# A change to a kernel

A Trainium2 kernel in raw Bass. Each change is traced through the code before it is run; then its result is given, and at the end why.

## The inputs

From the reference program:

~~~python
D_MODEL = 2048
BATCH = 1
SEQ = 256
DEPTH = 2
GRID_W = 64
HEAD_DIM = 128
A_HEADS = 8
A_KV_HEADS = 2
B_HEADS = 4
B_Q_LORA = 512
B_KV_LORA = 256
B_NOPE = 128
B_ROPE = 64
B_V = 128
C_HEADS = 4
WIN_ROWS = 8
WIN_COLS = 16
D_MIX = A_HEADS * HEAD_DIM + B_HEADS * B_V + C_HEADS * HEAD_DIM
Q_BLOCK = 128
ROPE_THETA = 10000.0
NORM_EPS = 1e-6
IN_SPLITS = (
    A_HEADS * HEAD_DIM,
    A_KV_HEADS * HEAD_DIM,
    A_KV_HEADS * HEAD_DIM,
    A_HEADS * HEAD_DIM,
    B_Q_LORA,
    B_KV_LORA,
    B_ROPE,
    B_HEADS * B_V,
    C_HEADS * HEAD_DIM,
    C_HEADS * HEAD_DIM,
    C_HEADS * HEAD_DIM,
    C_HEADS * HEAD_DIM,
)
D_IN = sum(IN_SPLITS)
DEPTH_2 = 1
MIX_WIDTH = D_MODEL
NSA_HEAD_DIM = 64
NSA_HEADS = (MIX_WIDTH // 2) // NSA_HEAD_DIM
NSA_KV_HEADS = max(1, NSA_HEADS // 4)
NSA_GROUP = NSA_HEADS // NSA_KV_HEADS
NSA_WIDTH = NSA_HEADS * NSA_HEAD_DIM
NSA_KV_WIDTH = NSA_KV_HEADS * NSA_HEAD_DIM
CMP_LEN = 32
CMP_STRIDE = 16
CMP_HIDDEN = 128
EPS = 1e-6
def setup_inputs(seed=0):
    out = dict(first_inputs(seed))
    for name, value in second_inputs(seed + 1).items():
        if name != "x":
            out[name + "_2"] = value
    return out
def setup_inputs(seed=0):
    import zlib
    import numpy as np
    out = dict(_drawn_inputs(seed))
    spreads = {}
    factors = {'b_q_norm': 2.673,
     'b_ada_2': 7.85,
     'g_norm_mix_2': 8.0,
     'g_norm_ffn_2': 26.553,
     'g_norm_final_2': 8.058,
     'cmp_pe_k_2': 8.0,
     'cmp_pe_v_2': 43.693,
     'cmp_k_w1_2': 3.299,
     'cmp_k_w2_2': 3.147,
     'g_nsa_out_2': 64.0,
     'g_ret_out_2': 8.0,
     'peer_u_2': 2.669}
    for name, (base, spread) in spreads.items():
        noise = np.random.default_rng([zlib.crc32(name.encode()), seed]).standard_normal(out[name].shape)
        drawn = base * np.exp(spread * noise) if base else spread * noise
        out[name] = __import__('jax').numpy.asarray(drawn.astype(out[name].dtype))
    for name, factor in factors.items():
        out[name] = (out[name] * factor).astype(out[name].dtype)
    return out
~~~

## The kernel

This version passes the check below. Parts that the changes do not touch are left out, as marked.

~~~python
from contextlib import ExitStack
import numpy as np
import concourse.bass as bass
from concourse import mybir
# ... lines 5 to 11 stand in the diff
AX = mybir.AxisListType.X
SEQ, DM = 256, 2048
T = SEQ // P
KD = DM // P
LAYERS = 2
HD = 128
GRID = 64
EPS = 1e-6
MASKED = -1e30
NSA_HEADS, NSA_D = 16, 64
CMP_LEN, CMP_STRIDE = 32, 16
NCMP = (SEQ - CMP_LEN) // CMP_STRIDE + 1
RET_HEADS = 8
PEER_HEADS, KEYS, TOPK = 8, 128, 16
PAIRS = PEER_HEADS * TOPK
MODS = 6
R = 4
UNIT = 2048
TM_G, FM_G, LAT_G, WO_G = 6, 6, 1, 4
LAYER_G = TM_G + FM_G + LAT_G + WO_G
TM2_G, FM2_G, CMP_G, WQ_G = 3, 10, 1, 4
G_TM2 = LAYERS * LAYER_G
G_FM2 = G_TM2 + TM2_G
G_CMP = G_FM2 + FM2_G
G_WO2 = G_CMP + CMP_G
G_WQ = G_WO2 + WO_G
G_EXP = G_WQ + WQ_G
PARTS = 4
PART = KEYS // PARTS
PART_G = PART // R
EXPERT_ORDER = ("U0", "U1", "V0", "U2", "V1", "U3", "V2", "V3")
G_OF = {name: G_EXP + i * PART_G for i, name in enumerate(EXPERT_ORDER)}
HALVED = "V2"
PASS_G = PART_G // 2
GROUPS = G_EXP + len(EXPERT_ORDER) * PART_G
BATCH = 8
assert SEQ // BATCH == PART
ADA_UNIT = DM // 2
ADA_UNITS = MODS * KD * 2
ADA_TM, ADA_FM, ADA_WO = 20, 20, 16
ADA_LAYER = ADA_TM + ADA_FM + ADA_WO
ADA_TM2, ADA_FM2, ADA_WO2 = 24, 40, 16
A_TM2 = LAYERS * ADA_LAYER
A_FM2 = A_TM2 + ADA_TM2
A_WO2 = A_FM2 + ADA_FM2
assert A_WO2 + ADA_WO2 == ADA_UNITS
MOD_CUTS = (0, A_TM2 // 2, A_WO2 // 2, ADA_UNITS // 2)
A_Q, A_K, A_V, B_CQ, C_V, B_CKV, B_KR, TM_W = 0, 1024, 1280, 1536, 2048, 2560, 2816, 3072
QK_HEADS = 10
ROUNDS = 8
TM_END = B_KR + 64 - (TM_G - 1) * 512
GATE_CHUNKS = 16
C_Q, C_K, FM_C = 16, 20, 24
V_S, V_W, V_R, TM2_W = 0, 256, 512, 1536
NQ, KC, VC, KS, KW, RQ, RK, RG, FM2_C = 0, 8, 10, 12, 14, 16, 24, 32, 40
NGATE = 3 * NSA_HEADS
SMALL = {}
_at = 0
for _name, _n in (("ident", P), ("one", 1), ("pow", 32), ("g_pre", 4 * KD), ("b_qn", 2 * 4), ("b_kvn", 2 * 2),
                  ("b_ada", MODS * KD), ("iota", P)):
    SMALL[_name] = (_at, _n)
    _at += _n
SMALL_W = _at
CONST1 = {}
_at = 0
for _name, _n in (("cos", T * 128), ("sin", T * 128), ("cos_b", T * 64), ("sin_b", T * 64),
                  ("g_qk", LAYERS * 2 * 128), ("nbr", SEQ)):
    CONST1[_name] = (_at, _n)
    _at += _n
CONST1_W = _at
CONST2 = {}
_at = 0
for _name, _n in (("dist", 3 * P), ("cmp_bias", NSA_HEADS * T * NCMP), ("w_gate", KD * NGATE), ("row_ok", T),
                  ("w2k", P), ("w2v", NSA_D), ("pe", 2 * CMP_LEN), ("g_nsa", 8), ("g_ret", 8)):
    CONST2[_name] = (_at, _n)
    _at += _n
CONST2_W = _at
DECAY_W = RET_HEADS * 3 * P
SLOPES = np.exp2(-8.0 * (np.arange(NSA_HEADS, dtype=np.float32) + 1.0) / NSA_HEADS).astype(np.float32)
def nsa_chunk(h):
    g, r = h // 4, h % 4
    return (g // 2) * 4 + r, g % 2
def blocks(unit, cols):
    if cols == 512:
        return unit
    return unit.rearrange("p (k c) -> p k c", c=512)[:, :, 0:cols]
FM_SLOTS = FM_G * R
FM_MODS = [()] * 8 + [(a,) for a in range(8)] + [(8 + 2 * a, 9 + 2 * a) for a in range(4)] + [(16 + a,) for a in range(4)]
assert len(FM_MODS) == FM_SLOTS and sum(map(len, FM_MODS)) == ADA_FM
class Steps:
    def __init__(self, eng, sem):
        self.eng, self.sem, self.base, self.n = eng, sem, 0, 0
    def region(self, base):
        self.base, self.n = base, 0
    def __call__(self, ins):
        ins.then_inc(self.sem, 1)
        self.n += 1
    def done(self):
        self.eng.wait_ge(self.sem, self.base + self.n)
DVE_STEPS, POOL_STEPS = 58, 8
HH = 4672
# ... lines 113 to 119 stand in the diff
    def sb(name, shape, dt=F32):
        return ctx.enter_context(nc.sbuf_tensor(name, shape, dt))
    def sem(name):
        return ctx.enter_context(nc.semaphore(name))
    with ctx:
        X = sb("X", [P, T, DM])
        ring = sb("ring", [P, R, UNIT])
        aring = sb("aring", [P, 2, ADA_UNIT])
        SM = sb("SM", [P, SMALL_W])
        mod = sb("mod", [P, MODS * KD])
        mod_parts = sb("mod_parts", [P, ADA_UNITS])
        gsc = sb("gsc", [P, 2, KD])
        stat = sb("stat", [P, 384])
        with ExitStack() as before_experts:
            BIG = before_experts.enter_context(nc.sbuf_tensor("BIG", [P, 2 * PART * SEQ + ACTS], F32))
        pairs = []
# ... lines 136 to 148 stand in the diff
        hh, hl = hhl[:, :, 0, :], hhl[:, :, 1, :]
        wh, wl = sb("wh", [P, 2, UNIT], F32R), sb("wl", [P, 2, UNIT], F32R)
        act_e = [sb("act0", [P, PART, SEQ]), sb("act1", [P, PART, SEQ])]
        ps = ctx.enter_context(nc.psum_tensor("ps", [P, 8, 512], F32))
        def area(at, *dims, buf=BIG):
            n = int(np.prod(dims))
            v = buf[:, at:at + n]
            if len(dims) == 1:
                return v
            names = "abcd"[:len(dims)]
            spec = "p (" + " ".join(names) + ") -> p " + " ".join(names)
            return v.rearrange(spec, **dict(zip(names, dims)))
        def small_of(name, *dims):
            at, n = SMALL[name]
            return area(at, *(dims or (n,)), buf=SM)
        ident, one, power = small_of("ident"), small_of("one"), small_of("pow")
        g_pre = small_of("g_pre", 4, KD)
        g_cq, g_ckv = small_of("b_qn", 2, 4), small_of("b_kvn", 2, 2)
        Xn = area(ACTS, T, DM)
        hT = area(ACTS + 6144, KD, SEQ)
        Y = area(ACTS, T, DM)
        crow = area(256, 2, ADA_UNIT)
        PT = area(ACTS, T, TM_W)
        PF = area(ACTS + 6144, FM_C, SEQ)
        OT = PF[:, 0:KD, :]
        ROT, C1 = ACTS + 12288, ACTS + 14848
        rot1, rot2 = area(ROT, QK_HEADS, HD), area(ROT + 1280, QK_HEADS, HD)
        junk = [area(ROT + 1280, 512), area(ROT, 512)]
        krot = area(0, 2, T, 64)
        qkT = area(WH, QK_HEADS, SEQ)
        cqT, ckvT = area(WH + 2560, 4, SEQ), area(WH + 3584, 2, SEQ)
        qnT, qpT = area(WL, 4, SEQ), area(WL + 1024, 4, SEQ)
        knT, kpT = area(WL + 2048, 4, SEQ), area(WL + 3072, SEQ)
        prob = [area(HH + 1024 * i, 2, T, SEQ) for i in range(2)]
        probT = [area(HH + 2048 + 1024 * i, 2, T, SEQ) for i in range(2)]
        nbias = area(HH + 4096, 4, T, SEQ)
        vB = area(HH + 6144, T, 512)
        qpe, qpe2 = area(HH + 7168, T, 4, 64), area(HH + 7680, T, 4, 64)
        gpost = area(ACTS + 6144 + KD * SEQ, DM)
        lsquares = area(ROT, T, 512)
        def c1(name, *dims):
            at, n = CONST1[name]
            return area(C1 + at, *(dims or (n,)))
        PT2 = area(ACTS, T, TM2_W)
        PF2 = area(ACTS + 3072, FM2_C, SEQ)
        C2 = ACTS + 13312
        KCZ = C2 + CONST2_W
        kcz = area(KCZ, 4, 16)
        hid = area(KCZ + 64, 2, 64)
        vcmp = area(KCZ + 192, 4, NSA_D)
        cprob = area(KCZ + 448, T * NSA_HEADS, NCMP)
        OT2 = [PF2[:, NQ:NQ + 8, :], PF2[:, RG:RG + 8, :]]
        decay3 = [area(256 + DM, 4, 3 * P), area(WL + 1536, 4, 3 * P)]
        cprobT = area(HH, T * NSA_HEADS, P)
        nprob = [area(HH, 4, 3 * P), area(HH + 1536, 4, 3 * P)]
        ntmp = area(HH + 3072, T, 4, NSA_D)
        cmp_in = [area(HH + 4096, 4, CMP_LEN, NCMP), area(HH + 6016, 4, CMP_LEN, NCMP)]
        yret = area(HH + 4096, T * RET_HEADS, HD)
        kz = area(WH, 2, 4, SEQ)
        square = area(WH, 2048)
        onsa = area(WH + 2048, T * NSA_HEADS, NSA_D)
        nprobT = area(WL, 4, 3 * P)
        def c2(name, *dims):
            at, n = CONST2[name]
            return area(C2 + at, *(dims or (n,)))
        flat = [act_e[i][:, :, :].rearrange("p a b -> p (a b)") for i in range(2)]
        table = area(2 * SEQ * 2, 2304)
        side = aring[:, :, :].rearrange("p a b -> p (a b)")
        qP = area(0, 16, SEQ, buf=flat[0])
        score = area(0, T, 16, KEYS, buf=flat[1])
        cand = area(4096, PEER_HEADS, TOPK, TOPK, buf=flat[1])
        match = area(6144, PEER_HEADS, TOPK, TOPK, buf=flat[1])
        half_v = area(0, 16, TOPK, buf=table)
        half_i = area(256, 16, TOPK, buf=table).bitcast(U32)
        half_f = area(512, 16, TOPK, buf=table)
        top_v = area(768, PEER_HEADS, TOPK, buf=table)
        pick = area(896, PEER_HEADS, TOPK, buf=table).bitcast(U32)
        pick_i = area(1024, PEER_HEADS, TOPK, buf=table).bitcast(U32)
        pick_j = area(1152, PEER_HEADS, TOPK, buf=table).bitcast(U32)
        pick_fi = area(1280, PEER_HEADS, TOPK, buf=table)
        pick_fj = area(1408, PEER_HEADS, TOPK, buf=table)
        route = area(1536, 3, T, PAIRS, buf=table)
        gsum = [area(76, PART, BATCH, buf=stat), area(0, PART, BATCH, buf=spare)]
        gate_left = area(0, SEQ, buf=spare)
        keyT = area(0, 16, KEYS, buf=side)
# ... lines 234 to 294 left out
        hot_step, sum_step, hot_done, g_full, g_used = sem("hot_step"), sem("sum_step"), sem("hot_done"), sem("g_full"), sem("g_used")
# ... lines 296 to 327 left out
        def _(pe):
# ... lines 329 to 651 left out
            def batch(n, b, bank):
                pe.wait_ge(hot_done, n + 1)
                for j in range(BATCH):
                    at = (j % 4) * TOKEN_COLS
                    last = mm(ps[:, bank + j // 4, at:at + GATE_PARTS * PART], hot1[:, b, j, :],
                              hot2[:, b, :, j, :], start=True, stop=True)
# ... lines 658 to 680 left out
            def down_quarter(q):
                pe.wait_ge(g_used, (q + 1) * PART)
# ... lines 683 to 705 left out
            def down_halves(q):
                pe.wait_ge(g_used, (q + 1) * PART)
                pe.wait_ge(fm_free, N_U + PARTS * PART + R)
                for p in range(2):
                    g0, n0 = G_OF[HALVED] + p * PASS_G, (q + 1) * PART + p * PASS_G * R
                    if p:
                        pe.wait_ge(g_used, n0)
# ... lines 713 to 748 left out
        def _(act):
# ... lines 750 to 970 left out
            def down_halves(q):
                for p in range(2):
# ... lines 973 to 980 left out
                    else:
                        high(G_OF["V3"], 0)
                        act.wait_ge(g_used, PARTS * PART)
# ... lines 984 to 990 left out
            def up_quarter(q):
# ... lines 992 to 1027 left out
                elif q == PARTS - 1:
                    act.wait_ge(g_used, q * PART)
                    high_pair(g + 1, 0, 0)
                else:
                    high(g + 1, 0)
                    act.wait_ge(g_used, q * PART)
# ... lines 1034 to 1151 left out
        def _(dve):
            v = nc.vector
            st = Steps(dve, dve_step)
            tt, ts, stt = v.tensor_tensor, v.tensor_scalar, v.scalar_tensor_tensor
            def normed(i):
                dve.wait_ge(prs_done, i + 1)
                for block in range(4):
                    cols = slice(block * 512, (block + 1) * 512)
                    for t in range(T):
                        ts(Xn[:, t, cols], X[:, t, cols], rstd2[:, t:t + 1], None, ALU.mult).then_inc(xn_done, 1)
            def prenorm(i, use, scale, shift, first=0):
                normed(i)
                def shifted(part):
                    b = 2 * part
                    dve.wait_ge(ht_full, 8 * i + (b + 1))
                    for kk in range(2):
                        k = 2 * b + kk
                        o, src = hT[:, k, :], ps[:, (b + first) % 8, kk * SEQ:(kk + 1) * SEQ]
                        ts(o, src, scale(k), shift(k), ALU.mult, ALU.add).then_inc(ht_dve, 1)
# ... lines 1171 to 1180 left out
            def low_part(src, use, part):
                k = slice(4 * part, 4 * part + 4)
                dve.wait_ge(hh_done, use * 4 + (part + 1))
                tt(hl[:, k, :], src, hh[:, k, :].bitcast(F32), ALU.subtract).then_inc(hl_done, 1)
# ... lines 1185 to 1189 left out
            def low(g, c, cols=512):
                dve.wait_ge(hi_done, g * R + (c + 1))
                return tt(blocks(wl[:, c % 2, :], cols), blocks(ring[:, c, :], cols), blocks(wh[:, c % 2, :].bitcast(F32), cols),
                          ALU.subtract)
# ... lines 1194 to 1198 left out
            def modulation(first, j):
# ... lines 1200 to 1202 left out
                stt(w, w, 1.0, crow[:, h, :], ALU.mult, ALU.mult,
# ... lines 1204 to 1234 left out
            with dve.Fori(0, LAYERS) as l:
# ... lines 1236 to 1241 left out
                for b in range(8):
                    dve.wait_ge(nh_done, l * 8 + (b + 1))
                    for k in (2 * b, 2 * b + 1):
                        ins = stt(hl[:, k, :], ps[:, b, (k % 2) * SEQ:(k % 2 + 1) * SEQ], gcol[:, k:k + 1],
                                  hh[:, k, :].bitcast(F32), ALU.mult, ALU.subtract)
# ... lines 1247 to 1260 left out
                def squares_of(t):
# ... lines 1262 to 1265 left out
                    st(stt(junk[t], cq, 1.0, cq, ALU.mult, ALU.mult, accum_out=ssq[:, 20 + t:21 + t]))
                    st.done()
                    st(stt(junk[t][:, 0:256], ckv, 1.0, ckv, ALU.mult, ALU.mult, accum_out=ssq[:, 22 + t:23 + t]))
                    st(v.tensor_reduce(ssq[:, 10 * t:10 * t + 10], sq, AX, ALU.add))
                    st.done()
                def latents():
                    for t in range(T):
                        for at, n, j in ((B_CQ, 512, 20), (B_CKV, 256, 22)):
                            st(ts(PT[:, t, at:at + n], PT[:, t, at:at + n], rsq[:, j + t:j + t + 1], None, ALU.mult))
# ... lines 1275 to 1316 left out
                for k in range(6):
                    dve.wait_ge(tr_full, 8 * l + (6 + k // 2))
                    o = cqT[:, k, :] if k < 4 else ckvT[:, k - 4, :]
                    ts(o, ps[:, 5 + k // 2, (k % 2) * SEQ:(k % 2 + 1) * SEQ], glat[:, k:k + 1], None,
                       ALU.mult).then_inc(lt_done, 1)
                def maxima(j):
# ... lines 1323 to 1327 left out
                    if i == 3:
                        dve.wait_ge(bias_masked, l + 1)
                        dve.wait_ge(t_full, ROUNDS * l + (j - 1))
                        stt(prob[buf].rearrange("p h t k -> p (h t k)"), pair.rearrange("p h k -> p (h k)"), HD ** -0.5,
# ... lines 1332 to 1336 left out
                    ts(nb[:, buf, 0:4], mx[:, buf, 0:4], -scale, None, ALU.mult).then_inc(nb_done, 1)
# ... lines 1338 to 1398 left out
                stt(X[:, 0, :], Y[:, 0, :], rstd2[:, 0:1], X[:, 0, :], ALU.mult, ALU.add).then_inc(x_done, 1)
                for half in range(2):
                    w = slice(half * (DM // 2), (half + 1) * (DM // 2))
                    stt(X[:, 1, w], Y[:, 1, w], rstd2[:, 1:2], X[:, 1, w], ALU.mult, ALU.add).then_inc(x_done if half else x_half, 1)
# ... lines 1403 to 1407 left out
            def scales(a, j):
                stt(gsc[:, a, :], mod[:, j * KD:(j + 1) * KD], 1.0, g_pre[:, LAYERS + a, :], ALU.add, ALU.mult).then_inc(gsc_done, 1)
# ... lines 1410 to 1461 left out
            st(stt(cp, ps[:, 7, 0:T * NSA_HEADS * NCMP], NSA_D ** -0.5, c2("cmp_bias"), ALU.mult, ALU.add))
# ... lines 1463 to 1465 left out
            tt(cprob, cprob, cmx.unsqueeze(2).to_broadcast([P, 32, NCMP]), ALU.subtract).then_inc(cs_done, 1)
# ... lines 1467 to 1473 left out
            for t in range(T):
                cols = slice(t * NSA_HEADS, (t + 1) * NSA_HEADS)
                st(stt(cw[:, cols], cmx[:, cols], c2("row_ok")[:, t:t + 1], gwv[:, t, :, 0], ALU.mult, ALU.mult))
# ... lines 1477 to 1485 left out
            def nmax(i):
# ... lines 1487 to 1491 left out
                for r in range(4):
                    st(stt(buf[:, r, :], dist, float(-SLOPES[4 * g + r] * NSA_D ** 0.5), ps[:, r, 0:3 * P], ALU.mult, ALU.add))
# ... lines 1494 to 1497 left out
                ts(nb[:, i % 2, :], mx[:, i % 2, :], -NSA_D ** -0.5, None, ALU.mult).then_inc(n_nb, 1)
# ... lines 1499 to 1536 left out
            st(ts(crs[:, 0:16], crs[:, 0:16], 1.0 / HD, None, ALU.mult))
            st.done()
            st(tt(yret, yret, crs[:, 0:16].unsqueeze(2).to_broadcast([P, 16, HD]), ALU.subtract))
# ... lines 1540 to 1548 left out
            for c in range(8):
                dve.wait_ge(ot_full, 4 + c // 2 + 1)
                stt(OT2[1][:, c, :], ps[:, 4 + c // 2, (c % 2) * SEQ:(c % 2 + 1) * SEQ], c2("g_ret")[:, c:c + 1],
# ... lines 1552 to 1577 left out
            def low_v(g, c, q):
                low(g, c)
                chunk = (g - G_OF[f"V{q}"]) * R + c
                tt(stage_l[:, c % 2, :], act_e[q % 2][:, chunk, :], stage_h[:, c % 2, :].bitcast(F32),
                   ALU.subtract).then_inc(lo_done, 1)
            for j in range(WQ_G * R):
                next_low(G_WQ + j // R, j % R)
                if j:
                    column_sum(qP, N_WQ + j - 1, (j - 1) % R, j - 1)
            column_sum(qP, N_WQ + WQ_G * R - 1, R - 1, WQ_G * R - 1)
            dve.wait_ge(sc_full, 1)
            v.tensor_copy(score[:, 1].rearrange("p a b -> p (a b)"), ps[:, 4:8, :].rearrange("p a b -> p (a b)")).then_inc(sc_done, 1)
            dve.wait_ge(sc_done, 2)
            ahead_n = [0]
            def ahead():
                if ahead_n[0] < PART:
                    ahead_n[0] += 1
                    u = G_OF["U0"] * R + ahead_n[0]
                    low(u // R, u % R).then_inc(lo_done, 1)
            def top16(rows, values, indices):
                n = len(rows)
                for j in range(n):
                    st(v.max(values[j][:, 0:8], rows[j]))
                ahead()
                st.done()
                for j in range(n):
                    st(v.max_index(indices[j][:, 0:8], values[j][:, 0:8], rows[j]))
                ahead()
                st.done()
                for j in range(n):
                    st(v.match_replace(rows[j], values[j][:, 0:8], rows[j], -3.0e38))
                ahead()
                st.done()
                for j in range(n):
                    st(v.max(values[j][:, 8:16], rows[j]))
                ahead()
                st.done()
                for j in range(n):
                    st(v.max_index(indices[j][:, 8:16], values[j][:, 8:16], rows[j]))
                ahead()
                st.done()
            iota16 = small_of("iota")[:, 0:TOPK]
            st(v.tensor_copy(iota_row[:, :], small_of("iota")))
            for t in range(T):
                top16([score[:, t, j, :] for j in range(16)], [half_v[:, j, :] for j in range(16)],
                      [half_i[:, j, :] for j in range(16)])
                st(v.tensor_copy(half_f, half_i))
                hv = half_v.rearrange("p (h s) k -> p h s k", s=2)
                st(tt(cand, hv[:, :, 0, :].unsqueeze(3).to_broadcast([P, PEER_HEADS, TOPK, TOPK]),
                      hv[:, :, 1, :].unsqueeze(2).to_broadcast([P, PEER_HEADS, TOPK, TOPK]), ALU.add))
                st.done()
                top16([cand[:, h].rearrange("p a b -> p (a b)") for h in range(PEER_HEADS)],
                      [top_v[:, h, :] for h in range(PEER_HEADS)], [pick[:, h, :] for h in range(PEER_HEADS)])
                st(ts(pick_i, pick, 4, None, ALU.logical_shift_right))
                st(ts(pick_j, pick, 15, None, ALU.bitwise_and))
                st.done()
                st(v.tensor_copy(pick_fi, pick_i))
                st(v.tensor_copy(pick_fj, pick_j))
                st.done()
                hf = half_f.rearrange("p (h s) k -> p h s k", s=2)
                for s, which in ((0, pick_fi), (1, pick_fj)):
                    shape = [P, PEER_HEADS * TOPK, TOPK]
                    m3 = match.rearrange("p h a b -> p (h a) b")
                    st(tt(m3, which.rearrange("p h k -> p (h k)").unsqueeze(2).to_broadcast(shape),
                          iota16[:, None, :].to_broadcast(shape), ALU.is_equal))
                    st.done()
                    st(tt(match, match, hf[:, :, s, :].unsqueeze(2).to_broadcast([P, PEER_HEADS, TOPK, TOPK]), ALU.mult))
                    st.done()
                    st(v.tensor_reduce(route[:, s, t, :], m3, AX, ALU.add))
                    ahead()
                    st.done()
                gates = route[:, 2, t, :].rearrange("p (h k) -> p h k", h=PEER_HEADS)
                tt(gates, top_v, top_v[:, :, 0:1].to_broadcast([P, PEER_HEADS, TOPK]), ALU.subtract).then_inc(rexp_in, 1)
            while ahead_n[0] < PART:
                ahead()
            for t in range(T):
                gates = route[:, 2, t, :].rearrange("p (h k) -> p h k", h=PEER_HEADS)
                dve.wait_ge(rexp_done, t + 1)
                st(v.tensor_reduce(hs[:, 0:8], gates, AX, ALU.add))
                st.done()
                st(v.reciprocal(hs[:, 8:16], hs[:, 0:8]))
                st.done()
                tt(gates, gates, hs[:, 8:16].unsqueeze(2).to_broadcast([P, PEER_HEADS, TOPK]), ALU.mult).then_inc(routed, 1)
                dve.wait_ge(routed, t + 1)
            dve.wait_ge(rt_full, 1)
            gate_at = gate_parts[:, :].rearrange("p (n g t two) -> p n g t two", g=GATE_PARTS, t=BATCH, two=2)
            def twice(row):
# ... lines 1665 to 1679 stand in the diff
            def halves(row):
                return row.rearrange("p t (a two) -> p t a two", two=2)
            def counts(a, n):
                row = iota_row[:, a:a + n].rearrange("p (a two) -> p a two", two=2)
                return row.unsqueeze(1).to_broadcast([P, BATCH, n // 2, 2])
            def hot_first(t0, b):
                tt(halves(hot1[:, b, :, :]), pairs_of(index[:, 0, :, :], t0, KEYS), counts(0, KEYS), ALU.is_equal)
            def hot_second(q, n, t0, b):
                tt(halves(equal2[:, b, :, :]), pairs_of(index[:, 1, :, :], t0, PART), counts(q * PART, PART),
                   ALU.is_equal).then_inc(hot_step, 1)
                dve.wait_ge(hot_step, n + 1)
                tt(hot2[:, b, :, :, :].rearrange("p g t (a two) -> p (g t) a two", two=2),
                   equal2[:, b, :, :].rearrange("p t s -> p (t s)").unsqueeze(1).to_broadcast([P, GATE_PARTS, BATCH * PART]),
                   gate_parts[:, bass.ds(t0 * (2 * GATE_PARTS), BATCH * GATE_PARTS * 2)].rearrange(
                       "p (g two) -> p g two", two=2).unsqueeze(2).to_broadcast([P, GATE_PARTS * BATCH, PART // 2, 2]),
                   ALU.mult).then_inc(hot_done, 1)
            def gate_sum(n, bank, b):
                dve.wait_ge(g_full, n + 1)
                src = ps[:, bank:bank + 2, :].rearrange("p k c -> p (k c)").rearrange("p (t s i) -> p i t s", t=BATCH, s=4)
                v.tensor_reduce(gsum[b], src[:, :, :, 0:GATE_PARTS], AX, ALU.add).then_inc(sum_step, 1)
# ... lines 1700 to 1706 stand in the diff
            def gate_ahead(q, n, t0, c):
                hot_first(t0 + BATCH, (c + 1) % 2)
                hot_second(q, n + 1, t0 + BATCH, (c + 1) % 2)
            def gate_take(q, n, t0, c, bank=0, apart=2):
                gate_sum(n, bank + apart * (c % 2), c % 2)
                gated(q, n, t0, c % 2)
            def gate_slots(q, g, i, begins=False):
                dst = act_e[(q + 1) % 2]
                for c in range(R):
                    n, t0 = i * R + (q * PART + c), i * R * BATCH + c * BATCH
                    gate_ahead(q, n, t0, c)
                    gate_take(q, n, t0, c)
                    low(g + (c + 1) // R, (c + 1) % R).then_inc(lo_done, 1)
                    if c or not begins:
                        column_sum(dst, i * R + (N_U + q * PART + c - 1), (c - 1) % R, i * R + (c - 1))
            def take_sum(q):
                y = ysum[q % 2]
                dve.wait_ge(g2_done, 1)
                tt(y[:, 1, :], ps[:, 4:8, :].rearrange("p a b -> p (a b)"), gate2row, ALU.mult).then_inc(y_used, 1)
            def add_sum(q):
                y = ysum[q % 2]
                dve.wait_ge(y_used, 2 * (q + 1) + 2 * (q // 3))
                st(tt(y[:, 0, :], y[:, 0, :], gate2row, ALU.mult))
                st.done()
                for t in range(T):
                    tt(X[:, t, :], X[:, t, :], y[:, t, :], ALU.add).then_inc(x_done, 1)
                dve.wait_ge(x_done, T * (LAYERS + 3 + q + q // 3))
            def low_pair(g, c, chunk):
                low(g, c)
                tt(pairs[c % 2][:, 1, :, :], act_e[0][:, bass.ds(chunk, 2), :], pairs[c % 2][:, 0, :, :].bitcast(F32),
                   ALU.subtract).then_inc(lo_done, 1)
            def take_half(p):
                dve.wait_ge(unit_done, (G_OF[HALVED] + (p + 1) * PASS_G) * R)
                tt(ysum2[:, 1, :], ps[:, 4 + 2 * p:6 + 2 * p, :].rearrange("p a b -> p (a b)"),
                   gate2row[:, p * (DM // 2):(p + 1) * (DM // 2)], ALU.mult).then_inc(y_used, 1)
            def add_half(p):
                cols = slice(p * (DM // 2), (p + 1) * (DM // 2))
                dve.wait_ge(y_used, 2 * (PARTS - 2) + 2 * (p + 1))
                st(tt(ysum2[:, 0, :], ysum2[:, 0, :], gate2row[:, cols], ALU.mult))
                st.done()
                for t in range(T):
                    tt(X[:, t, cols], X[:, t, cols], ysum2[:, t, :], ALU.add).then_inc(x_done, 1)
                dve.wait_ge(x_done, T * (LAYERS + 5 + p))
            def down_halves(q):
                for p in range(2):
                    g0, b0 = G_OF[HALVED] + p * PASS_G, p * PASS_G * R
                    n0, bank = (q + 1) * PART + b0, 2 * (1 - p)
                    if p:
                        take_half(0)
                    with dve.Fori(0, PASS_G - 1) as i:
                        for c in range(R):
                            gate_ahead(q + 1, i * R + (n0 + c), i * (R * BATCH) + (b0 + c) * BATCH, c)
                            gate_take(q + 1, i * R + (n0 + c), i * (R * BATCH) + (b0 + c) * BATCH, c, bank, 4)
                            low_pair(i + (g0 + (c + 1) // R), (c + 1) % R, i * (2 * R) + 2 * (c + 1))
                    if p:
                        add_half(0)
                    i = PASS_G - 1
                    for c in range(R):
                        n, t0 = n0 + i * R + c, (b0 + i * R + c) * BATCH
                        if p == 0 or c < R - 1:
                            gate_ahead(q + 1, n, t0, c)
                            gate_take(q + 1, n, t0, c, bank, 4)
                        if c < R - 1:
                            low_pair(g0 + i, c + 1, PART - 2 * R + 2 * (c + 1))
                        elif p == 0:
                            low_pair(g0 + i + 1, 0, 0)
                        else:
                            gate_sum(n, bank + 4 * (c % 2), c % 2)
                            gated(q + 1, n, t0, c % 2)
                            dve.wait_ge(g_used, PARTS * PART)
                            low_v(G_OF["V3"], 0, q + 1)
            def up_quarter(q):
                g0 = G_OF[f"U{q}"]
                if q > 1:
                    dve.wait_ge(unit_done, g0 * R)
                    take_sum(q - 2)
                if q == 1:
                    dve.wait_ge(fm_free, N_U + PART + R)
                else:
                    dve.wait_ge(shaped, SHAPED_U + (q - 1) * PART)
# ... lines 1787 to 1791 left out
                g, n, t0 = g0 + PART_G - 1, q * PART - R, SEQ - R * BATCH
                dst, chunk = act_e[q % 2], PART - R
                for c in range(R - 1):
                    gate_ahead(q - 1, n + c, t0 + c * BATCH, c)
                    gate_take(q - 1, n + c, t0 + c * BATCH, c)
# ... lines 1797 to 1799 left out
                gated(q - 1, n + R - 1, t0 + (R - 1) * BATCH, (R - 1) % 2)
                dve.wait_ge(g_used, q * PART)
# ... lines 1802 to 1834 left out
            for t in range(T):
                stt(X[:, t, :], X[:, t, :], rstd2[:, t:t + 1], gfin, ALU.mult, ALU.mult).then_inc(fin_ready, 1)
# ... lines 1837 to 1855 left out
def weight_stream(a):
# ... lines 1857 to 1887 left out
    u = a["peer_u_2"][0].reshape(KEYS, KEYS, KD, P).transpose(1, 3, 2, 0).reshape(KEYS, P, UNIT)
    v = a["peer_v_2"][0].reshape(KEYS, KEYS, DM).transpose(1, 0, 2)
# ... lines 1890 to 1915 left out
def host(a):
# ... lines 1917 to 1962 left out
    return {
        "stream": weight_stream(a), "ada": np.ascontiguousarray(ada), "cond": np.ascontiguousarray(rep(a["c_2"])), "small": small, "const1": const1,
        "const2": const2, "decays": np.ascontiguousarray(decay.astype(np.float32)),
        "keys": np.ascontiguousarray(a["peer_sub_keys_2"][0].reshape(16, KEYS, P).transpose(2, 0, 1).reshape(P, -1)),
# ... lines 1967 to 1980 left out
~~~

## The check

Each version is built for the chip and then run in the instruction-level simulator with its race detector on. The run must end, and the outputs must be finite and agree with the reference within bounds. A version can fail by a data race, a semaphore race, a deadlock, NaN or inf, wrong values, a read of memory that it has not written, or a refusal by the build. The simulator fills memory that was never written with NaN and refuses most reads of bytes that still belong to an earlier tile.

## Change 1, to the kernel above

~~~diff
--- before.py
+++ after.py
@@ -5,7 +5,7 @@
 P = 128
 F32 = mybir.dt.float32
 F32R = mybir.dt.float32r
-BF16 = mybir.dt.bfloat16
+F16 = mybir.dt.float16
 U32 = mybir.dt.uint32
 ALU = mybir.AluOpType
 ACT = mybir.ActivationFunctionType
@@ -113,7 +113,8 @@
 WH = HH + 2 * KD * SEQ
 WL = WH + 2 * UNIT
 ACTS = WL + 2 * UNIT
-GATE_PARTS = 3
+GATE_PARTS = 2
+GATE_SCALE = 2.0 ** 15
 TOKEN_COLS = 128
 def block(nc, stream, ada, cond, small, const1, const2, decays, keys, nbr_bias, g_post, g_final, x, out):
     ctx = ExitStack()
@@ -136,13 +137,13 @@
         with ExitStack() as before_stage:
             pairs.append(before_stage.enter_context(nc.sbuf_tensor("pairs0", [P, 2, 2, SEQ], F32R)))
         stage_h, stage_l = sb("stage_h", [P, 2, SEQ], F32R), sb("stage_l", [P, 2, SEQ], F32R)
-        hot1 = sb("hot1", [P, 2, BATCH, KEYS], BF16)
-        hot2 = sb("hot2", [P, 2, GATE_PARTS, BATCH, PART], BF16)
-        equal2 = sb("equal2", [P, 2, BATCH, PART], BF16)
+        hot1 = sb("hot1", [P, 2, BATCH, KEYS], F16)
+        hot2 = sb("hot2", [P, 2, GATE_PARTS, BATCH, PART], F16)
+        equal2 = sb("equal2", [P, 2, BATCH, PART], F16)
         spare = sb("spare", [P, 256])
-        iota_row = sb("iota_row", [P, KEYS], BF16)
-        gate_parts = sb("gate_parts", [P, SEQ * GATE_PARTS * 2], BF16)
-        index = sb("index", [P, 2, SEQ, 2], BF16)
+        iota_row = sb("iota_row", [P, KEYS], F16)
+        gate_parts = sb("gate_parts", [P, SEQ * GATE_PARTS * 2], F16)
+        index = sb("index", [P, 2, SEQ, 2], F16)
         with ExitStack() as before_hh:
             pairs.append(before_hh.enter_context(nc.sbuf_tensor("pairs1", [P, 2, 2, SEQ], F32R)))
         hhl = sb("hhl", [P, KD, 2, SEQ], F32R)
@@ -1665,15 +1666,12 @@
                 return row.rearrange("p (n t) -> p n t", t=BATCH).unsqueeze(3).to_broadcast([P, SEQ // BATCH, BATCH, 2])
             def of_batches(row):
                 return row.rearrange("p (n t) -> p n t", t=BATCH)
-            st(v.tensor_copy(gate_at[:, :, 0, :, :], twice(ps[:, 2, 0:SEQ])))
+            st(ts(gate_at[:, :, 0, :, :], twice(ps[:, 2, 0:SEQ]), GATE_SCALE, None, ALU.mult))
             st(v.tensor_copy(index[:, :, :, :], ps[:, 0:2, 0:SEQ].unsqueeze(3).to_broadcast([P, 2, SEQ, 2])))
             st.done()
-            st(tt(of_batches(gate_left), of_batches(ps[:, 2, 0:SEQ]), gate_at[:, :, 0, :, 0], ALU.subtract))
+            st(stt(of_batches(gate_left), of_batches(ps[:, 2, 0:SEQ]), GATE_SCALE, gate_at[:, :, 0, :, 0], ALU.mult, ALU.subtract))
             st.done()
             st(v.tensor_copy(gate_at[:, :, 1, :, :], twice(gate_left)))
-            st.done()
-            for two in range(2):
-                st(tt(gate_at[:, :, 2, :, two], of_batches(gate_left), gate_at[:, :, 1, :, two], ALU.subtract))
             st.done()
             def pairs_of(table, t0, n):
                 return table[:, bass.ds(t0, BATCH), :].unsqueeze(2).to_broadcast([P, BATCH, n // 2, 2])
@@ -1700,7 +1698,7 @@
             def gated(q, n, t0, b):
                 dve.wait_ge(sum_step, n + 1)
                 o = act_e[q % 2][:, :, bass.ds(t0, BATCH)]
-                tt(o, o, gsum[b], ALU.mult).then_inc(g_used, 1)
+                stt(o, gsum[b], 1.0 / GATE_SCALE, o, ALU.mult, ALU.mult).then_inc(g_used, 1)
             def first_batch(q):
                 hot_first(0, 0)
                 hot_second(q, q * PART, 0, 0)
~~~

### Trace

1. The diff, hunk by hunk.
- Hunk 1: the name `BF16` is replaced by `F16 = mybir.dt.float16`.
- Hunk 2: `GATE_PARTS` goes from 3 to 2; `GATE_SCALE = 2.0 ** 15` is new. `TOKEN_COLS` stays 128.
- Hunk 3: `hot1`, `hot2`, `equal2`, `iota_row`, `gate_parts` and `index` become fp16. `hot2` shrinks to [P, 2, 2, 8, 32], `gate_parts` to 1024 elements.
- Hunk 4: part 0 of `gate_at` is written by a `tensor_scalar` multiply from `ps[:, 2]`; `gate_left` by an `stt`; part 2's writes and one `st.done()` go, with two increments of `dve_step`.
- Hunk 5: `gated` becomes an `stt` on `gsum[b]` and `act_e[q % 2]`, still incrementing `g_used`.

2. The removed name. Does any use of `BF16` survive? The six uses in hunk 3 are all changed, and no printed line holds another. Lines left out cannot be searched. Both dtypes are 2 bytes, so no tensor grows; `hot2` and `gate_parts` shrink, so space only falls.

3. Range and exactness in fp16. `index` holds key numbers 0..127 and `iota_row` holds 0..127; both are exact in fp16, so `is_equal` in `hot_first` and `hot_second` still gives 0 or 1. The gates come from `tt(gates, top_v, top_v[:, :, 0:1]..., ALU.subtract)`, an exponential step on ScalarE (left out, behind `rexp_done`), and a multiply by the reciprocal of the sum of 16. So a gate lies in [0, 1]. Can the scaled gate overflow? The largest is about 1 × 32768, and fp16 reaches 65504. An error of a few hundred ULP in the exponential still leaves each gate at most about 1 after the normalisation. No inf arises in part 0.

4. Precision of two parts. Take g = 0.3: scaled 9830.4, fp16 spacing 8 in [8192, 16384), part 0 = 9832, remainder −1.6. The multiply by 2^15 is exact in fp32 and the subtraction of a near value is exact, so `gate_left` is the true remainder. Part 1 rounds −1.6 with spacing 2^-10, leaving a relative error near 5e-8 of the gate. In general two 11-bit parts give about 22 bits, against 24 for three bf16 parts. What of small gates? fp16 normals end at 2^-14, which is a gate of 2^-29. Even if values below that were flushed to zero, the absolute loss per gate is under 2^-29, beside gates that sum to 1 per head. The Trainium skill does not say how fp16 subnormals are treated, and this bound holds either way.

5. The `hot2` product. `equal2` is 0 or 1, so each `hot2` element is 0 or a gate part, exact in fp16. Element counts: output `p (g t) a two` is 16 × 16 × 2 = 512. The first input is broadcast to [P, 2, 256] = 512. The second slices `bass.ds(t0 * 4, 32)`, viewed as 16 × 2, broadcast to [P, 16, 16, 2] = 512. The layout of `gate_at` is (n g t two), 2 × 8 × 2 = 32 elements a batch. For t0 = 0 the slice is 0..32; t0 = 8 gives 32..64; t0 = 248 gives 992..1024, the exact end of the 1024 elements. Batch n starts at 32n = t0 × 4, which agrees.

6. The matmul and its reader. `mm(ps[:, bank + j // 4, at:at + GATE_PARTS * PART], ...)` with `at = (j % 4) * TOKEN_COLS` now writes 64 columns: 0..64, 128..192, 256..320, 384..448 in each of two banks. The moving operand `hot2[:, b, :, j, :]` has 2 × 32 = 64 elements. Each matmul has `start=True, stop=True`, so it overwrites its own columns; the Trainium skill (PSUM — Partial Sum Buffer) states that a first matmul clears bits, not data, so earlier tokens in the bank stay. Does `gate_sum` read a column no longer written? It views 1024 columns as (t=8, s=4, i=32) and reads `src[:, :, :, 0:GATE_PARTS]`, s = 0..1, which is columns 128t..128t+64. That matches the writes for t = 0 (0..64) and t = 7 (bank+1, 384..448). Columns 64..96 of each token are neither written nor read here. The sum in PSUM is fp32, so even several heads choosing one expert (at most 8 × 32768) cannot overflow. The body of `mm` is left out. No skill page lists fp16 by name for a matmul operand, though the Tensor page treats non-fp32 inputs together; both operands share the dtype.

7. Ordering in hunk 4, all on VectorE. The `ts` follows `dve.wait_ge(rt_full, 1)` and reads the same PSUM bank the copy read. Sequence: `ts` and the `index` copy, `st.done()`; the `stt` reads part 0 and writes `gate_left`, `st.done()`; the copy reads `gate_left` and writes part 1, then the kept `st.done()`. Each read-after-write has a wait on `dve_step`, and the last one covers `gate_parts` before `hot_second`. The hunk removes the `st.done()` before part 2's loop and keeps the one after it, so one stands after the part 1 copy. The `stt` takes one PSUM tensor input and one SBUF input, within the rule of the PSUM page that a VectorE instruction has at most one tensor input from PSUM. Its operands have two free dims, [32, 8], as does its output. The result is `(gate × 2^15) − part 0`, in the order the other `stt` calls use.

8. Counts on `dve_step`. Two increments are gone. `Steps.done` waits on `self.base + self.n`, computed as the code is traced, so later waits fall by two together with the increments. Is a fixed constant involved? `DVE_STEPS = 58` is used in lines left out, as are the `region` calls. The printed gate loops use `hot_step`, `sum_step`, `hot_done` and `g_used`, and `add_sum` and `add_half` use `st` outside any `Fori`. No printed wait on `dve_step` uses a literal.

9. `gated`. `stt(o, gsum[b], 1/2^15, o, mult, mult)` computes (gsum / 2^15) × o, removing the scale exactly, once. It reads and writes the same bytes as the old `tt`: `gsum[b]` [32, 8] and `act_e[q % 2][:, :, ds(t0, 8)]` [32, 8]. Both inputs start at partition 0. The wait `sum_step >= n + 1` and the single `g_used` increment are unchanged. In-place `stt` with the output equal to the second input appears in the `X` updates and overlaps exactly, element for element. New is a register-held `t0` on an `stt` operand inside `Fori`; fp32 offsets stay element aligned, and nothing printed refuses it.

10. `gsum[1]` and `gate_left` share `spare`. The last read of `gate_left` is the part 1 copy, closed by `st.done()` before any `gate_sum` writes `gsum[1]`.

11. Weighing. No overflow, no unwritten read, no lost wait and no shape mismatch was found. The riskiest new access is the reduce over PSUM columns after the narrower matmul, closed by `src[:, :, :, 0:GATE_PARTS]`. The riskiest value is the scaled gate, closed by 32768 < 65504. What remains is a possible builder refusal of the `stt` with a dynamic slice or of fp16 matmul operands, which no printed line shows. The forecast is a pass.

Verdict before the run: it passes the check (chance of passing: 82 in 100).

### Result

The version read memory that it had not written, or went out of bounds.

~~~text
RuntimeError: Attempt to read data for sbuf tensor iota_row (id: 22) accessed memory that's potentially conflicting with
  - BIG (line 135, 
~~~

## Trying a fix

The message names `iota_row` as the tensor read and `BIG`, made at line 135, as the conflicting tensor; it is cut there. `BIG` is released before the expert tensors are allocated, so they reuse its bytes. Counted in fp32 words, `table` is 1024..3328, and `route[:, 2]` is its end, 3072..3328. `iota_row` started at 3328; narrowing `hot2` from 768 to 512 words moves it to 3072..3136. It is copied before the top-16 loop, then `gates` overwrites it, and `counts` reads it. Narrowing `gate_parts` loses 256 more words, so `hhl` starts at 4160 while `HH` says 4672, shifting `wh`, `wl` and `act_e` too. This repair restores both offsets. A gap after each narrowed tensor restores every old address; changing `HH` alone would not free `iota_row`.

~~~diff
--- before.py
+++ after.py
@@ -140,8 +140,10 @@
         hot1 = sb("hot1", [P, 2, BATCH, KEYS], F16)
         hot2 = sb("hot2", [P, 2, GATE_PARTS, BATCH, PART], F16)
+        sb("hot_gap", [P, 256])
         equal2 = sb("equal2", [P, 2, BATCH, PART], F16)
         spare = sb("spare", [P, 256])
         iota_row = sb("iota_row", [P, KEYS], F16)
         gate_parts = sb("gate_parts", [P, SEQ * GATE_PARTS * 2], F16)
+        sb("gate_gap", [P, 256])
         index = sb("index", [P, 2, SEQ, 2], F16)
         with ExitStack() as before_hh:
~~~

With the gaps, `iota_row` is again 3328..3392, just past `table`, and `hhl` starts at 4672, equal to `HH`. The total returns to that of the passing kernel, so space cannot overflow. The gaps are never read. What the first fault may have hidden is everything after the first `counts` read: the fp16 matmuls, the `stt` in `gated` with a register offset, the two-part precision, and left-out constants tied to `dve_step`. None of these looks wrong in the printed lines. Chance of passing: 88 in 100.

The patched version passed the check.

The run confirms that restoring the old addresses cures the fault; the patched version was not run on a chip. Both gaps went in together, so no run shows that the 256 words after `gate_parts` were needed, though the sum to `HH` supports them. The patch keeps both fp16 parts and adds no wait. It gives up the 512 words that the narrowing saved. No other printed place needs mending.

## Why change 1 failed

The rule that decides is the check's: the simulator refuses most reads, as one tensor, of bytes last written through another. What protected `iota_row` before the change was its address alone. It began exactly where `table` ends, and no wait or copy guarded its value between the early `tensor_copy` and the reads through `counts`.

A chip would be harmed too, since `is_equal` would compare indices with fp32 gate bits (not run).

The trace in hindsight. Step 2 stopped too early: "`hot2` and `gate_parts` shrink, so space only falls". No tensor grows, but the step took sizes as a matter of the space total alone, and no step worked out the addresses of the tensors that moved. The printed code showed the dependence: `before_experts` releases `BIG` at once, `table` is a fixed area of `BIG`, and `HH = 4672` is a literal. Adding up the new sizes and comparing the sum with `HH` would have exposed the shift.

Step 3 was false in saying that `iota_row` holds 0..127 when `counts` reads it: it did not ask who writes those bytes in between. Step 9 was false in saying that `gated` touches the same bytes as the old `tt`: the elements are the same, but `act_e` had moved down by 512 words and `spare`, which holds `gsum[1]`, by 256. Step 10 missed that `spare` also lies over `route`, which is harmless there if, as its place in the code suggests, `dve.wait_ge(rt_full, 1)` waits for the last read of `route`: `gate_left` is written only after that wait. The lines that raise `rt_full` are left out. Step 11's list of dangers left out a write to the same bytes through another tensor, so its forecast of a pass was false. The counts in steps 5 and 6 hold, and the patched version keeps those lines.

To carry over. Where tensors are allocated over a released buffer that is still addressed by fixed offsets, a change to the size of one of them can move all later ones. Add up the addresses again, compare them with literals such as `HH`, and check each moved tensor against the areas written between its write and its read.
